# A change to a kernel

A Trainium2 kernel in Tile. Each change is traced through the code before it is run; then its result is given, and at the end why.

## The inputs

From the reference program:

~~~python
D_MODEL = 1024
BATCH = 1
SEQ = 1024
DEPTH = 1
NSA_HEADS = 8
NSA_KV_HEADS = 2
NSA_GROUP = NSA_HEADS // NSA_KV_HEADS
HEAD_DIM = 64
CMP_BLOCK = 32
CMP_STRIDE = 16
CMP_HIDDEN = 256
SEL_BLOCK = 64
SEL_TOPK = 8
WINDOW = 256
WIN_QBLOCK = 128
FORCE_SCORE = 1.0e4
RET_HEADS = 4
RET_QK_DIM = 64
RET_V_DIM = 128
RET_CHUNK = 128
D_FF = 4 * D_MODEL
ROPE_THETA = 10000.0
EPS = 1e-6
NEG_INF = -1.0e30
NSA_Q_DIM = NSA_HEADS * HEAD_DIM
NSA_KV_DIM = NSA_KV_HEADS * HEAD_DIM
NSA_GATE_DIM = 3 * NSA_HEADS
RET_QK_WIDTH = RET_HEADS * RET_QK_DIM
RET_V_WIDTH = RET_HEADS * RET_V_DIM
MIX_WIDTH = NSA_Q_DIM + RET_V_WIDTH
IN_SIZES = [NSA_Q_DIM, NSA_KV_DIM, NSA_KV_DIM, NSA_KV_DIM, NSA_KV_DIM, NSA_KV_DIM, NSA_KV_DIM,
            NSA_GATE_DIM, RET_QK_WIDTH, RET_QK_WIDTH, RET_V_WIDTH, RET_V_WIDTH]
IN_WIDTH = sum(IN_SIZES)
kernel_name = "hybrid_nsa_retention_sqrelu"
_drawn_inputs = setup_inputs
def setup_inputs(seed: int = 0) -> dict:
    key = jax.random.key(seed)
    ks = jax.random.split(key, 16)
    nrm = lambda k, shape, s: jax.random.normal(k, shape, jnp.float32) * s
    L = DEPTH
    return {
        "x": nrm(ks[0], (BATCH, SEQ, D_MODEL), 1.0),
        "ln1_w": 1.0 + nrm(ks[1], (L, D_MODEL), 0.02),
        "w_in": nrm(ks[2], (L, D_MODEL, IN_WIDTH), D_MODEL ** -0.5),
        "q_norm_w": 1.0 + nrm(ks[3], (L, HEAD_DIM), 0.02),
        "k_norm_w": 1.0 + nrm(ks[4], (L, 3, HEAD_DIM), 0.02),
        "cmp_pe_k": nrm(ks[5], (L, CMP_BLOCK, HEAD_DIM), 0.02),
        "cmp_pe_v": nrm(ks[6], (L, CMP_BLOCK, HEAD_DIM), 0.02),
        "cmp_wk1": nrm(ks[7], (L, CMP_BLOCK * HEAD_DIM, CMP_HIDDEN), (CMP_BLOCK * HEAD_DIM) ** -0.5),
        "cmp_wk2": nrm(ks[8], (L, CMP_HIDDEN, HEAD_DIM), CMP_HIDDEN ** -0.5),
        "cmp_wv1": nrm(ks[9], (L, CMP_BLOCK * HEAD_DIM, CMP_HIDDEN), (CMP_BLOCK * HEAD_DIM) ** -0.5),
        "cmp_wv2": nrm(ks[10], (L, CMP_HIDDEN, HEAD_DIM), CMP_HIDDEN ** -0.5),
        "ret_norm_w": 1.0 + nrm(ks[11], (L, RET_HEADS, RET_V_DIM), 0.02),
        "w_out": nrm(ks[12], (L, MIX_WIDTH, D_MODEL), MIX_WIDTH ** -0.5),
        "ln2_w": 1.0 + nrm(ks[13], (L, D_MODEL), 0.02),
        "w_up": nrm(ks[14], (L, D_MODEL, D_FF), D_MODEL ** -0.5),
        "w_down": nrm(ks[15], (L, D_FF, D_MODEL), D_FF ** -0.5),
    }
def setup_inputs(seed=0):
    import zlib
    import numpy as np
    out = dict(_drawn_inputs(seed))
    spreads = {}
    factors = {'ln1_w': 2.973,
     'q_norm_w': 8.0,
     'k_norm_w': 8.0,
     'cmp_pe_k': 26.662,
     'cmp_pe_v': 64.0,
     'ret_norm_w': 6.565,
     'ln2_w': 9.545}
    for name, (base, spread) in spreads.items():
        noise = np.random.default_rng([zlib.crc32(name.encode()), seed]).standard_normal(out[name].shape)
        drawn = base * np.exp(spread * noise) if base else spread * noise
        out[name] = __import__('jax').numpy.asarray(drawn.astype(out[name].dtype))
    for name, factor in factors.items():
        out[name] = (out[name] * factor).astype(out[name].dtype)
    return out
~~~

## The kernel

This version passes the check below. Parts that the changes do not touch are left out, as marked.

~~~python
import itertools
import math
from contextlib import ExitStack, nullcontext
import numpy as np
import concourse.bass as bass
import concourse.tile as tile
from concourse import mybir
from concourse._compat import with_exitstack
F32 = mybir.dt.float32
F32R = mybir.dt.float32r
I32 = mybir.dt.int32
AF = mybir.ActivationFunctionType
ALU = mybir.AluOpType
AX = mybir.AxisListType
PSUM = bass.MemoryType.PSUM
DRAM = bass.MemoryType.DRAM
S = 1024
D = 1024
NK = 8
NH = 8
NT = 8
FF = 4096
EPS = 1e-6
BIG = 1.0e30
WBUF, RBUF, XBUF, VBUF, PBUF, TBUF = 6, 2, 6, 2, 5, 4
SB, WOR, RL, RT = 3, 2, 5, 3
CR, RR, RR2, RATE = 0.5, 0.7, 1.0, [0.85, 0.6, 0.45, 0.4, 0.5, 0.6, 0.55, 0.4, 1.0]
BANKS = {"A1": [0, 1, 2, 3, 4], "M1": [5, 6], "C1": [7], "S2": [5, 6, 7], "T2": [0, 1, 2], "O2": [3], "A2": [4],
         "S3": [5, 6], "M3": [0, 1, 2], "A3": [4, 7, 3], "A4": [4, 7, 3, 5, 6, 2], "R4": [0, 1], "UX": [0, 1, 2], "UY": [3, 4, 7], "UZ": [5, 6], "DX": [2, 0, 1], "DY": [3, 4], "DZ": [5, 6, 7]}
PIECES = ["C", "KW", "Q0", "Q1", "RQ", "RK", "RVA", "RVB", "RG0", "RG1"]
TAB = {"C": 0, "KW": 1, "Q0": 1, "Q1": 1, "RQ": 2, "RK": 3}
WCOL = {"C": 16, "KW": 18, "Q0": 20, "Q1": 20}
RETW = 22
NVEC = 26
def weave(main, side, ratio):
    due = 0.0
    for _ in main:
        due += ratio
        while due >= 1.0:
            due -= 1.0
            if next(side, "end") == "end":
                due = -1e9
    for _ in side:
        pass
def blend(a, b, side, ratio):
    due = 0.0
    while True:
        x, y = next(a, "end"), next(b, "end")
        if x == "end" and y == "end":
            return
        due += ratio
        while due >= 1.0:
            due -= 1.0
            next(side, None)
def alternate(a, b):
    while True:
        x, y = next(a, "end"), next(b, "end")
        if x == "end" and y == "end":
            return
        yield
def staggered(gens):
    old = iter(())
    for g in gens:
        for step in g:
            yield
            if step == "tail":
                break
            next(old, None)
        yield from old
        old = g
    yield from old
def chain(*gens):
    for g in gens:
        yield from g
@with_exitstack
def hybrid_layer(ctx, tc, xT, x, wfm, wv, vecs, pe, w1, w2, w_out, w_up, w_down,
                 ident_d, bones_d, tabs, cmask_d, cau_d, win_d, tri_d, rowm_d, selc_d, out):
    nc = tc.nc
    dram = ctx.enter_context(tc.tile_pool(name="dram", bufs=1, space=DRAM))
    top = ctx.enter_context(tc.tile_pool(name="top", bufs=1))
    cst = ctx.enter_context(tc.tile_pool(name="cst", side="right", bufs=1))
    anchor = []
    def paced():
        return tc.issue_after(anchor[0]) if anchor else nullcontext()
    banks = ctx.enter_context(tc.tile_pool(name="banks", reuse_waits="tile", bufs=1, space=PSUM))
    class Ring:
        def widen(self):
            self.banks = itertools.cycle(BANKS["A2"] + BANKS["S2"][:2])
        def __init__(self, name):
            self.banks = itertools.cycle(BANKS[name])
        def tile(self, shape, dtype, name, tag=None):
            return banks.tile(shape, dtype, name=name, tag=f"bank{next(self.banks)}")
    def const(name, src, shape, pool):
        t = pool.tile(shape, F32, name=name)
        nc.gpsimd.dma_start(t, src)
        return t
    vec = top.tile([128, NVEC], F32, name="vec")
    nc.sync.dma_start(vec, vecs)
    ones = top.tile([128, 128], F32, name="ones")
    nc.vector.memset(ones, 1.0)
    dC = dram.tile([128, 2, 2, S + 64], F32R, name="dC")
    dK = dram.tile([128, 2, 2, S], F32R, name="dK")
    dQ = [dram.tile([128, 2, 2, S], F32R, name=f"dQ{g}") for g in range(2)]
    dRQ = dram.tile([128, 2, 2, S], F32R, name="dRQ")
    dRK = dram.tile([128, 2, 2, S], F32R, name="dRK")
    dRV = [dram.tile([NT, 128, 2, 2, 128], F32R, name=f"dRV{j}") for j in range(2)]
    dRG = [dram.tile([NT, 128, 2, 128], F32, name=f"dRG{j}") for j in range(2)]
    dV = dram.tile([NT, 128, 4, 2, 64], F32R, name="dV")
    dH = [dram.tile([128, S], F32, name=f"dH{o}") for o in range(NK)]
    dU = [[dram.tile([128, 2, 512], F32R, name=f"dU{p}{n}") for n in range(7)] for p in range(16)]
    dMix = [dram.tile([128, 2, S], F32R, name=f"dMix{j}") for j in range(4)]
    r1 = cst.tile([128, NT + 56], F32, name="r1")[:, :NT]
    r1sq = cst.tile([128, NT], F32, name="r1sq")
    nr1 = cst.tile([128, NT], F32, name="nr1")
    r1sq64 = cst.tile([128, NT], F32, name="r1sq64")
    gates = cst.tile([128, NT, 24], F32, name="gates")
    kcy = cst.tile([128, 2, 2, 64], F32R, name="kcy")
    vcs = [cst.tile([128, 2, 2, 64], F32R, name=f"vcs{g}") for g in range(2)]
    def head(d, h, part):
        return d[32 * h:32 * h + 32, part]
    def move(dst, src, q=None):
        return (q or nc.sync).dma_start(dst.bitcast(F32), src.bitcast(F32)).ins
    def fetch(tile, d, h, ts, swap=0):
        for part in range(2):
            at = 64 * (part ^ swap)
            move(tile[at:at + 64], head(d, h, part)[:, :, ts])
    def sub_lo(lo, src, hi, eng=nc.vector):
        eng.tensor_tensor(lo, src, hi.bitcast(F32), op=ALU.subtract)
    def rsqrt(pool, v, shape, tag):
        y = pool.tile(shape, F32, name=tag + "_y", tag=tag + "_y")
        a = pool.tile(shape, F32, name=tag + "_a", tag=tag + "_a")
        nc.vector.tensor_scalar(y.bitcast(I32), v.bitcast(I32), scalar1=-0.5, scalar2=1597463007.0,
                                op0=ALU.mult, op1=ALU.add)
        for n in range(3):
            nc.vector.tensor_tensor(a, y, y, op=ALU.mult)
            nc.vector.scalar_tensor_tensor(a, a, -0.5, v, op0=ALU.mult, op1=ALU.mult)
            nc.vector.scalar_tensor_tensor(v if n == 2 else y, a, 1.5, y, op0=ALU.add, op1=ALU.mult)
    st = ExitStack()
    xp = st.enter_context(tc.tile_pool(name="xp", reuse_waits="tile", bufs=1))
    wp = st.enter_context(tc.tile_pool(name="wp", reuse_waits="tile", bufs=WBUF))
    stage = ExitStack()
    sb = stage.enter_context(tc.tile_pool(name="sb", reuse_waits="tile", bufs=2))
    xhi = [xp.tile([128, S], F32R, name=f"xhi{k}") for k in range(NK)]
    xlo = [xp.tile([128, S], F32R, name=f"xlo{k}") for k in range(NK)]
# ... lines 145 to 147 left out
    def ahead():
        if len(chunks) < len(order):
            key = order[len(chunks)]
            chunks[key] = load_chunk(*key)
    def load_chunk(name, c):
        shape = [128, 4, 128] if name in TAB else [128, 2, 280 if name == "V" else 256]
        n = shape[1] * shape[2]
        src = wv[c] if name == "V" else wfm[PIECES.index(name), c]
        raw = wp.tile([128, 560], F32, name=f"wr_{name}{c}", tag="wraw", bufs=RBUF)
        hi = wp.tile([128, 560], F32R, name=f"wh_{name}{c}", tag="whi")
        lo = wp.tile([128, 560], F32R, name=f"wl_{name}{c}", tag="wlo")
        nc.sync.dma_start(raw[:, :n], src)
        nc.scalar.copy(hi[:, :n], raw[:, :n])
        sub_lo(lo[:, :n], raw[:, :n], hi[:, :n], nc.vector if name in ("C", "KW") else nc.gpsimd)
        return [w[:, :n].rearrange("p (k c) -> p k c", k=shape[1]) for w in (hi, lo)]
    def prep_x(k):
        raw = xr.tile([128, S], F32, name=f"xraw{k}", tag="raw")
        for h in range(2):
            ts = slice(512 * h, 512 * h + 512)
            nc.sync.dma_start(raw[:, ts], xT[k][:, ts])
            nc.scalar.activation(xhi[k][:, ts], raw[:, ts], AF.Copy, scale=vec[:, k:k + 1])
            nc.vector.scalar_tensor_tensor(xlo[k][:, ts], raw[:, ts], vec[:, k:k + 1], xhi[k][:, ts].bitcast(F32),
                                           op0=ALU.mult, op1=ALU.subtract)
        return raw
    def add_squares(k, raw, acc):
        sq = acc if k == 0 else xr.tile([128, S], F32, name=f"xsq{k}", tag="xsq", bufs=2)
        nc.scalar.activation(sq, raw, AF.Square)
        if k:
            nc.vector.tensor_tensor(acc, acc, sq, op=ALU.add)
    def stats(acc):
        ssum = pms.tile([128, NT], F32, name="ssum", tag="pt")
        for t in range(NT):
            nc.tensor.matmul(ssum[:, t:t + 1], acc[:, 128 * t:128 * t + 128], ones[:, 0:1], start=True, stop=True)
        nc.vector.tensor_scalar(r1, ssum, scalar1=1.0 / D, scalar2=EPS, op0=ALU.mult, op1=ALU.add)
        rsqrt(cst, r1, [128, NT], "r1n")
        nc.vector.tensor_tensor(r1sq, r1, r1, op=ALU.mult)
        nc.vector.tensor_scalar(nr1, r1, scalar1=-1.0, scalar2=None, op0=ALU.mult)
        nc.vector.tensor_scalar(r1sq64, r1sq, scalar1=1.0 / 64, scalar2=None, op0=ALU.mult)
    def mm3(ps, name, t, k, half):
        wh, wl = (w[:, k % 4] for w in chunks[name, 2 * t + k // 4])
        ts = slice(half * 512, half * 512 + 512)
        nc.tensor.matmul(ps, wh, xhi[k][:, ts], start=k == 0, stop=False)
        nc.tensor.matmul(ps, wh, xlo[k][:, ts], start=False, stop=False)
        nc.tensor.matmul(ps, wl, xhi[k][:, ts], start=False, stop=k == NK - 1)
    tables = {}
    def load_tables(name):
        if name in TAB:
            for half in range(2):
                if (TAB[name], half) not in tables:
                    tab = tables[TAB[name], half] = sb.tile([128, 2, 512], F32, name=f"tab_{name}{half}", tag="tab")
                    nc.sync.dma_start(tab, tabs[TAB[name], half])
    def drain_rope(name, half, pA, pB):
        t0 = half * 4
        ts = slice(half * 512, half * 512 + 512)
        tab = tables[TAB[name], half]
        cos, sin = tab[:, 0], tab[:, 1]
        t1 = sb.tile([128, 512], F32, name=f"t1_{name}{half}", tag="t1")
        t2 = sb.tile([128, 512], F32, name=f"t2_{name}{half}", tag="t2", bufs=1)
        t3 = sb.tile([128, 512], F32, name=f"t3_{name}{half}", tag="t3")
        t4 = sb.tile([128, 512], F32, name=f"t4_{name}{half}", tag="t4", bufs=1)
        if name in WCOL:
            raw = sb.tile([128, 2, 512], F32, name=f"raw_{name}{half}", tag="raw")
            sq = sb.tile([128, 2, 512], F32, name=f"sq_{name}{half}", tag="sq", bufs=1)
# ... lines 211 to 213 left out
            ss = pms.tile([128, 4, 4], F32, name=f"ss_{name}{half}", tag="pt")
# ... lines 215 to 217 left out
            s = sb.tile([128, 4, 4], F32, name=f"s_{name}{half}", tag="s")
# ... lines 219 to 227 left out
            sw = sb.tile([128, 16, 32], F32, name=f"sw_{name}{half}", tag="sw", bufs=1)
            nc.vector.tensor_copy(sw, s.rearrange("p t h -> p (t h)")[:, :, None].broadcast_to([128, 16, 32]))
            bc = pms.tile([128, 512], F32, name=f"bc_{name}{half}", tag="pt")
# ... lines 231 to 245 left out
        for j, o in ((0, t1), (1, t3)):
            stg = sb.tile([128, 2, 512], F32R, name=f"stg_{name}{half}{j}", tag="stg", bufs=SB)
# ... lines 248 to 250 left out
    def fm_piece(name, pp=None):
        load_tables(name)
        pp = pp or {}
        for t in range(2):
            for h in range(2):
                if (t, h) in pp:
                    continue
                p = pp[t, h] = pacc.tile([128, 512], F32, name=f"a_{name}{t}{h}", tag="acc")
# ... lines 259 to 267 left out
    def tm_piece(name):
        n = 280 if name == "V" else 256
        for t in range(NT):
            p = pacc.tile([128, 512], F32, name=f"a_{name}{t}", tag="acc")
# ... lines 272 to 282 left out
            if name[:2] == "RG":
                g = wp.tile([128, 2, 128], F32, name=f"g{name}{t}", tag="vs", bufs=VBUF)
# ... lines 285 to 288 left out
            stg = wp.tile([128, 512], F32R, name=f"vs{name}{t}", tag="vs", bufs=VBUF)
# ... lines 290 to 309 left out
    def compress():
        for g in range(2):
            nc.vector.memset(vcs[g].bitcast(F32), 0.0)
        w2r = cp.tile([128, 2, 2, 64], F32, name="w2r", bufs=1)
        nc.sync.dma_start(w2r, w2)
        w2h = cp.tile([128, 2, 2, 2, 64], F32R, name="w2h", bufs=1)
        w2l = cp.tile([128, 2, 2, 2, 64], F32R, name="w2l", bufs=1)
# ... lines 317 to 324 left out
        for kv in range(2):
            ext = cp.tile([128, 2, 2, S + 64], F32R, name=f"ext{kv}", tag="ext", bufs=1)
# ... lines 327 to 331 left out
            hid = cp.tile([128, 2, 2, 2, 64], F32R, name=f"hid{kv}", tag="hid", bufs=1)
            for hf in range(2):
                ps = pcp.tile([128, 2, 2, 66], F32, name=f"cps{kv}{hf}", tag="pt")
                for i in range(16):
                    if i % 4 == 0:
                        raw = cp.tile([128, 4, 128], F32, name=f"w1r{kv}{hf}{i}", tag="w1r", bufs=3)
# ... lines 338 to 341 left out
                        wh = cp.tile([128, 4, 128], F32R, name=f"w1h{kv}{hf}{i}", tag="w1h", bufs=3)
                        wl = cp.tile([128, 4, 128], F32R, name=f"w1l{kv}{hf}{i}", tag="w1l", bufs=3)
# ... lines 344 to 350 left out
                lo = cp.tile([128, 2, 66], F32, name=f"clo{kv}{hf}", tag="clo")
                pre = cp.tile([128, 2, 66], F32, name=f"cpre{kv}{hf}", tag="cpre")
                nc.scalar.copy(lo, ps[:, 1])
                nc.vector.tensor_tensor(pre, ps[:, 0], lo, op=ALU.add)
                act = cp.tile([128, 2, 64], F32, name=f"cact{kv}{hf}", tag="cact")
# ... lines 356 to 359 left out
            if kv == 0:
                ps = pcp.tile([128, 2, 64], F32, name="kcps", tag="pt")
# ... lines 362 to 366 left out
                both = cp.tile([128, 2, 64], F32R, name="kcb", bufs=1)
# ... lines 368 to 372 left out
            else:
                for g in range(2):
                    ps = pcp.tile([128, 64], F32, name=f"vcps{g}", tag="pt")
# ... lines 376 to 385 left out
    def retention(h, hf):
        half = slice(512 * hf, 512 * hf + 512)
        ry = rp.tile([128, 512], F32R, name=f"ry{h}{hf}", tag="ry", bufs=RL)
        rq = rp.tile([128, 512], F32R, name=f"rq{h}{hf}", tag="rq", bufs=RL)
        ryp = rp.tile([128, 512], F32R, name=f"ryp{h}{hf}", tag="ryp", bufs=RL)
        rv = rp.tile([128, 4, 2, 128], F32R, name=f"rv{h}{hf}", tag="rv", bufs=RL)
        rg = rp.tile([128, 4, 128], F32, name=f"rg{h}{hf}", tag="rg", bufs=RL)
# ... lines 393 to 400 left out
        if hf == 0:
            totals[h] = rp.tile([128, 128], F32, name=f"tot{h}", bufs=1)
        total = totals[h]
        yn = rp.tile([128, 4, 128], F32, name=f"yn{h}{hf}", tag="yn")
        for i in range(2):
            c, t0 = 2 * hf + i, 256 * i
            ps = psc.tile([128, 384], F32, name=f"ri{h}{c}", tag="s")
# ... lines 408 to 412 left out
            ih = rp.tile([128, 384], F32R, name=f"ih{h}{c}", tag="ih")
            il = rp.tile([128, 384], F32R, name=f"il{h}{c}", tag="il")
# ... lines 415 to 418 left out
            if c:
                sh = rp.tile([128, 2, 128], F32R, name=f"sh{h}{c}", tag="sh")
                nc.scalar.copy(sh[:, 0], total)
                sub_lo(sh[:, 1], total, sh[:, 0], nc.gpsimd)
            if c < 3:
                kd = rp.tile([128, 2, 2, 2, 64], F32R, name=f"kd{h}{c}", tag="kd")
                pt = pms.tile([128, 2, 128], F32, name=f"kp{h}{c}", tag="pt")
# ... lines 426 to 430 left out
            yc = pacc.tile([128, 2, 2, 128], F32, name=f"py{h}{c}", tag="acc")
# ... lines 432 to 442 left out
            if c < 3:
                state = pacc.tile([128, 512], F32, name=f"st{h}{c}", tag="acc")[:, :256]
# ... lines 445 to 455 left out
        bn = rp.tile([128, 4, 6], F32, name=f"bn{h}{hf}", tag="bn")
        mv = rp.tile([128, 4, 2], F32, name=f"mv{h}{hf}", tag="mv")
        v = rp.tile([128, 4], F32, name=f"vv{h}{hf}", tag="vv")
# ... lines 459 to 465 left out
        nb = rp.tile([128, 4], F32, name=f"nb{h}{hf}", tag="nb")
# ... lines 467 to 470 left out
        for _ in range(2):
            yield
        pb = pms.tile([128, 512], F32, name=f"rb{h}{hf}", tag="pt")
        for t in range(4):
            nc.tensor.transpose(pb[:, 128 * t:128 * t + 128], yn[:, t], ident)
        m2 = mixr[h, hf] = (mb if hf else ma).tile([128, 2, 512], F32R, name=f"mixr{h}{hf}", tag=f"m{h}")
# ... lines 477 to 480 left out
    def piece(name):
        return tm_piece(name) if name in ("V", "RVA", "RVB", "RG0", "RG1") else fm_piece(name)
    with ExitStack() as s1:
# ... lines 484 to 487 left out
        ps = {f: pacc.tile([128, 512], F32, name="a_%s%d%d" % f, tag="acc") for f in first}
        with tc.tile_pool(name="xr", side="right", reuse_waits="tile", bufs=XBUF) as xr:
            acc = xr.tile([128, S], F32, name="xacc", bufs=1)
# ... lines 491 to 509 left out
        pet = sb.tile([64, 2, 64], F32, name="pet", tag="t2", bufs=1)
        for kv in range(2):
            nc.sync.dma_start(pet[:, kv], pe[kv].rearrange("(j i) l -> i j l", j=2))
        peh = sb.tile([64, 2, 2, 64], F32R, name="peh", tag="t4", bufs=1)
# ... lines 514 to 518 left out
        with tc.tile_pool(name="cp", reuse_waits="tile", bufs=2) as cp:
# ... lines 520 to 522 left out
        ak = late.enter_context(tc.tile_pool(name="ak", side="right", reuse_waits="tile", bufs=3))
        ae = late.enter_context(tc.tile_pool(name="ae", side="right", reuse_waits="tile", bufs=1))
        def load_k(g, half):
            out = []
            ts = slice(512 * half, 512 * half + 512)
            for br in range(2):
                y = ak.tile([128, 512], F32R, name=f"y{br}{g}{half}", tag=f"y{br}")
                yp = ak.tile([128, 512], F32R, name=f"yp{br}{g}{half}", tag=f"yp{br}")
                fetch(y, dK, 2 * br + g, ts)
                fetch(yp, dK, 2 * br + g, ts, 1)
                out.append((y, yp))
            return out
        def load_v(g, half):
            v = ae.tile([128, 4, 2, 128], F32R, name=f"v{g}{half}", tag="v", bufs=3)
            for br in range(2):
                move(v[:, :, br], dV[4 * half:4 * half + 4, :, 2 * br + g].rearrange("t p a d -> p t (a d)"))
            return v
        def load_q(g, J):
            q = ae.tile([128, 4, 256], F32R, name=f"q{g}{J}", tag="q", bufs=2)
            for h in range(4):
                fetch(q[:, h], dQ[g], h, slice(256 * J, 256 * J + 256))
            return q
# ... lines 545 to 562 left out
    def attention(other):
        pcm, biases = {}, {}
        def compressed(g, J, q):
            bias = biases[g, J] = ap.tile([128, 2, 16], F32, name=f"sbias{g}{J}", tag="sbias")
            for u in range(2):
                t = 2 * J + u
                ps = psc.tile([128, 4, 2, 64], F32, name=f"sc{g}{t}", tag="s")
# ... lines 570 to 573 left out
                full = pcm[g, t] = ap.tile([128, 4, 64], F32, name=f"pcm{g}{t}", tag="pcm", bufs=4)
# ... lines 575 to 577 left out
                sm = ap.tile([128, 4, 4], F32, name=f"sm{g}{t}", tag="sm")
# ... lines 579 to 591 left out
                else:
                    nc.gpsimd.tensor_tensor(p, p, sm[:, 2, :, None].broadcast_to([128, 4, n]), op=ALU.mult)
                    yield
                    acc = ap.tile([128, 64], F32, name=f"pa{g}{t}", tag="pa", bufs=1)
                    sl = ap.tile([128, 16], F32, name=f"sl{g}{t}", tag="sl", bufs=1)
                    best = ap.tile([128, 8], F32, name=f"top{g}{t}", tag="top")
# ... lines 598 to 608 left out
        def scored(ps, qt, ks, c0, c1):
            for half in range(2):
                a, b = max(c0, 512 * half), min(c1, 512 * half + 512)
                if a < b:
                    for j in range(2):
                        nc.tensor.matmul(ps[:, a - c0:b - c0], qt, ks[half][j][:, a - 512 * half:b - 512 * half],
                                         start=j == 0, stop=j == 1)
        def scores(g, J, r, q, res):
            h = 4 * g + r
            ks, kw = ([keys.get((g, half), (None, None))[br] for half in range(2)] for br in range(2))
            sm = ap.tile([128, 3, 2, 2], F32, name=f"rs{J}{h}", tag="rs", bufs=4)
            mn = ap.tile([128, 2, 3], F32, name=f"mn{J}{h}", tag="mn", bufs=4)
            for u in range(2):
                t = 2 * J + u
                qt = q[:, r, u * 128:u * 128 + 128]
                buf = ap.tile([128, 1408], F32, name=f"p{J}{h}{u}", tag="p", bufs=PBUF)
                n = 128 * (t + 1)
                step = 0
                for col in range(0, n, 512):
                    w = min(512, n - col)
                    ps = psc.tile([128, 512], F32, name=f"ss{t}{h}{col}", tag="s")
# ... lines 630 to 654 left out
                ps = psc.tile([128, 512], F32, name=f"sw{t}{h}", tag="s")
# ... lines 656 to 671 left out
        def split_T(pt, w, nm):
            th = ap.tile([128, 512], F32R, name=f"th{nm}", tag="th", bufs=TBUF)
            tl = ap.tile([128, 512], F32R, name=f"tl{nm}", tag="tl", bufs=TBUF)
            nc.scalar.copy(th[:, :w], pt[:, :w])
            sub_lo(tl[:, :w], pt[:, :w], th[:, :w])
            return th, tl
        def cmp_T(g, J, rp_):
            pt = ppt.tile([128, 512], F32, name=f"ct{g}{J}{rp_}", tag="pt")
            for u in range(2):
                nc.tensor.transpose(pt[:, 128 * u:128 * u + 128],
                                    pcm[g, 2 * J + u][:, 2 * rp_:2 * rp_ + 2].rearrange("p a c -> p (a c)"), ident)
            ch = ap.tile([128, 256], F32R, name=f"ch{g}{J}{rp_}", tag="ch", bufs=1)
            cl = ap.tile([128, 256], F32R, name=f"cl{g}{J}{rp_}", tag="cl", bufs=1)
            nc.scalar.copy(ch, pt[:, :256])
            sub_lo(cl, pt[:, :256], ch)
            return ch, cl
        box = {}
        def values(g, J, r, res):
# ... lines 690 to 707 left out
            po = pov.tile([128, 256], F32, name=f"po{J}{h}", tag="o")
            todo = []
            def product():
                bank, parts, last = todo.pop(0)
                for n, (o, (kt, br, us, cols)) in enumerate(bank):
                    cs = slice(128 * us[0], 128 * us[-1] + 128)
                    end = last and n == len(bank) - 1
                    for q in parts:
                        mm = nc.tensor.matmul(po[:, cs], vals[g, kt // 4][:, kt % 4, br], q[:, o:o + 128 * len(us)],
                                              start=False, stop=end and q is parts[1])
                anchor[:] = [mm.ins]
            for i, bank in enumerate(banks):
                pt = ppt.tile([128, 512], F32, name=f"pt{J}{h}{i}", tag="pt")
# ... lines 721 to 736 left out
        def finish(J, h, po):
            hp, e = divmod(h, 2)
            if e == 0:
                box["m"] = ap.tile([128, 256], F32, name=f"mh{J}{hp}", tag="mh", bufs=1)
                box["t"] = ap.tile([128, 256], F32, name=f"mt{J}{hp}", tag="mt", bufs=1)
# ... lines 742 to 745 left out
            if e:
                m2 = ap.tile([128, 2, 256], F32R, name=f"m2{J}{hp}", tag="m2", bufs=1)
# ... lines 748 to 751 left out
        before = [iter(())] * 2
        for _ in compressed(0, 3, qs[0]):
# ... lines 754 to 773 left out
        for _ in other:
            pass
    stored, mixa, mixr, wo, hac, r2, totals = set(), {}, {}, {}, [], [], {}
    mxs = ExitStack()
    def load_wout(o, part, eng):
        raw = op.tile([128, 4, 128], F32, name=f"wor{o}{part}", tag="wor", bufs=WOR)
        nc.sync.dma_start(raw, w_out[o][:, 4 * part:4 * part + 4])
        wh = op.tile([128, 4, 128], F32R, name=f"woh{o}{part}", tag=f"woh{o}")
        wl = op.tile([128, 4, 128], F32R, name=f"wol{o}{part}", tag=f"wol{o}")
        nc.scalar.copy(wh, raw)
        sub_lo(wl, raw, wh, eng)
        wo[o, part] = wh, wl
    def load_mix(pool, hf):
        for k in range(4):
            m = mixa[k, hf] = pool.tile([128, 2, 512], F32R, name=f"mixa{k}{hf}", tag=f"m{k}")
            move(m, dMix[k][:, :, 512 * hf:512 * hf + 512])
    def product(p, o, part, mix, hf, ks=range(4)):
        wh, wl = wo[o, part]
        for k in ks:
            mh, ml = mix[k, hf][:, 0], mix[k, hf][:, 1]
            with paced():
                nc.tensor.matmul(p, wh[:, k], mh, start=k == ks[0], stop=False)
                nc.tensor.matmul(p, wh[:, k], ml, start=False, stop=False)
                nc.tensor.matmul(p, wl[:, k], mh, start=False, stop=k == ks[-1])
            yield
    def rows_a(hf):
        ts = slice(512 * hf, 512 * hf + 512)
        load_mix(mb if hf else ma, hf)
        for o in range(NK):
            p = pacc.tile([128, 512], F32, name=f"oa{o}{hf}", tag="acc")
            yield from product(p, o, 0, mixa, hf)
            nc.vector.tensor_tensor(hac[o][:, ts], p, hac[o][:, ts], op=ALU.add)
            yield
            if hf:
                load_wout(o, 1, nc.gpsimd)
            yield
    def rows_r(hf, ks=range(4), then=None, order=range(NK)):
        ts = slice(512 * hf, 512 * hf + 512)
        for o in order:
            p = pacc.tile([128, 512], F32, name=f"ob{o}{hf}{ks[0]}", tag="acc")
            yield from product(p, o, 1, mixr, hf, ks)
            nc.vector.tensor_tensor(hac[o][:, ts], p, hac[o][:, ts], op=ALU.add)
            if then:
                then(o, hf)
            yield
    def early():
        nonlocal op, ma, hs
        st.close()
        hs = ctx.enter_context(tc.tile_pool(name="hs", reuse_waits="tile", bufs=1))
        r2.append(hs.tile([128, S], F32, name="r2"))
        ma = ctx.enter_context(tc.tile_pool(name="ma", reuse_waits="tile", bufs=1))
        op = mxs.enter_context(tc.tile_pool(name="op", reuse_waits="tile", bufs=1))
        for o in range(NK):
            hac.append(hs.tile([128, S], F32, name=f"hac{o}", tag=f"hac{o}"))
# ... lines 828 to 830 left out
        while not all((k, J) in stored for k in range(4) for J in range(2)):
# ... lines 832 to 834 left out
    with ExitStack() as s1:
        ap = s1.enter_context(tc.tile_pool(name="at", side="right", reuse_waits="tile", bufs=2))
# ... lines 837 to 842 left out
    mb = mxs.enter_context(tc.tile_pool(name="mb", reuse_waits="tile", bufs=1))
    with ExitStack() as s1:
        rp = s1.enter_context(tc.tile_pool(name="rp", side="right", reuse_waits="tile", bufs=RT))
# ... lines 846 to 850 left out
    NU, NG = 16, 8
    raws = ctx.enter_context(tc.tile_pool(name="raws", side="right", reuse_waits="tile", bufs=3))
    ups = ExitStack()
    hp_ = ups.enter_context(tc.tile_pool(name="hp", side="right", reuse_waits="tile", bufs=1))
    fw = ups.enter_context(tc.tile_pool(name="fw", side="right", reuse_waits="tile", bufs=1))
    hhi = {n: [hp_.tile([128, 512], F32R, name=f"bh{n}{m}") for m in range(4)] for n in ("11", "21", "T2")}
    hlo = {"T2": [hp_.tile([128, 512], F32R, name=f"blT2{m}") for m in range(4)]}
    mas = [ma.tile([128, 2, 512], F32R, name=f"bl{k}", tag=f"m{k}") for k in range(4)]
    for i, n in enumerate(("11", "21")):
        hlo[n] = [t[:, i] for t in mas]
    def split(to, raw):
        nc.scalar.copy(to[0], raw)
        sub_lo(to[1], raw, to[0])
    def minus(out, a, b, op=ALU.subtract):
        nc.vector.tensor_tensor(out, a, b, op=op)
    def quarter(half, m, hf):
        return hac[4 * half + m][:, 512 * hf:512 * hf + 512]
    def raw_tile(nm):
        return raws.tile([128, S], F32, name=nm, tag="raw")
    def scaled(o, hf):
        ts = slice(512 * hf, 512 * hf + 512)
        nc.gpsimd.dma_start(dH[o][:, ts], hac[o][:, ts])
        nc.scalar.activation(hac[o][:, ts], hac[o][:, ts], AF.Copy, scale=vec[:, 8 + o:9 + o])
    def part(n, m):
        return hhi[n][m], hlo[n][m]
    def early_sums(m):
        t2 = fw.tile([128, 512], F32, name=f"t2{m}", tag="s", bufs=2)
        minus(quarter(0, m, 0), quarter(0, m, 1), quarter(0, m, 0))
        minus(t2, quarter(1, m, 1), quarter(0, m, 0))
        split(part("T2", m), t2)
        minus(quarter(1, m, 0), quarter(1, m, 0), t2)
    def late_sums():
        for m in range(4):
            split(part("T1", m), quarter(0, m, 0))
        for m in range(4):
            minus(quarter(0, m, 1), quarter(1, m, 1), quarter(0, m, 1))
            split(part("T3", m), quarter(0, m, 1))
        for m in range(4):
            split(part("T4", m), quarter(1, m, 0))
    slots = [itertools.chain([8, 9, 10, 11], itertools.cycle([8, 9, 10, 11, 0, 1])), itertools.cycle([0, 1, 2]),
             iter([3, 0, 1, 2, 3, 0, 1])]
# ... lines 892 to 894 left out
    def spot(name, shape=(128, 2, 512), dtype=F32R):
        pool, tag = next(spots)
        return places[pool].tile(list(shape), dtype, name=name, tag=tag)
    def operand(p, n):
        i = next(slots[max(0, p - NU + 3)])
        pool, tag = (hs, f"hac{i}") if i < 8 else (fw, f"wo{i}")
        t = pool.tile([128, 2, 512], F32R, name=f"w{n}_{p}", tag=tag)
        return t[:, 0], t[:, 1]
    wu, wr = {}, {}
    def fetch_up(p):
        if p < NU:
            wr[p] = [raw_tile(f"raw{p}{i}") for i in range(2)]
            for i, t in enumerate(wr[p]):
                nc.sync.dma_start(t, w_up[2 * p + i].rearrange("p k c -> p (k c)"))
    def blocks(p):
        return [t[:, 512 * j:512 * j + 512] for t in wr[p] for j in range(2)]
    def first_up(p):
        if p >= NU:
            return
        wu[p] = {}
        for n, t in zip(("11", "12") if p else ("11", "12", "21", "22"), blocks(p)):
            wu[p][n] = operand(p, n)
            split(wu[p][n], t)
    def sums_up(p):
        a1, a2, b1, b2 = blocks(p)
        s1 = fw.tile([128, 512], F32, name=f"s{p}", tag="s", bufs=2)
        minus(s1, b1, b2, ALU.add)
        minus(b1, a1, b1)
        minus(a1, s1, a1)
        minus(a2, a2, a1)
        del wr[p]
        for n, t in (("S2", a1), ("S1", s1), ("S3", b1), ("S4", a2), ("22", b2)):
            wu[p][n] = operand(p, n)
            split(wu[p][n], t)
    px, py_, pz = Ring("UX"), Ring("UY"), Ring("UZ")
    kept = {}
    def up(p):
        w = wu[p]
        def product(ps, wn, hn, first):
            wh, wl = w[wn]
            for m in range(4):
                cs = slice(128 * m, 128 * m + 128)
                bh, bl = part(hn, m)
                nc.tensor.matmul(ps, wh[:, cs], bh, start=first and m == 0, stop=False, skip_group_check=not first)
                nc.tensor.matmul(ps, wh[:, cs], bl, start=False, stop=False, skip_group_check=not first)
                nc.tensor.matmul(ps, wl[:, cs], bh, start=False, stop=m == 3, skip_group_check=not first)
        def temp(nm):
            return fp.tile([128, 512], F32, name=f"{nm}{p}", tag="tmp", bufs=11)
        def relu2(out, src):
            nc.scalar.activation(out, src, AF.Relu)
            nc.scalar.activation(out, out, AF.Square)
        def keep(n, t):
            if p == NU - 1:
                kept[n] = spot(f"k{n}_{p}")
                split((kept[n][:, 0], kept[n][:, 1]), t)
                return
            to = hs.tile([128, 2, 512], F32R, name=f"k{n}_{p}", tag=f"hac{next(stages[p >= NU - 3])}")
            split((to[:, 0], to[:, 1]), t)
            move(dU[p][n], to, nc.gpsimd)
        def sums(u11, u12, u22):
            minus(u11, u12, u11)
            keep(3, u11)
            minus(u12, u22, u12)
            keep(4, u12)
            minus(u22, u22, u11)
            keep(2, u22)
        def last(u21, t2):
            keep(1, u21)
            minus(u21, u21, t2)
            keep(6, u21)
        if p == 0:
            us = []
            for hf, pair in ((0, ("11", "21")), (1, ("12", "22"))):
                for i, ring in enumerate((px, py_)):
                    ps = ring.tile([128, 512], F32, name=f"pp{hf}{i}")
                    for j in range(2):
                        product(ps, f"{i + 1}{j + 1}", pair[j], j == 0)
                    us.append(temp(f"u{i}{hf}"))
                    relu2(us[-1], ps)
            yield
# ... lines 975 to 979 left out
        x = px.tile([128, 512], F32, name=f"px{p}")
        z = pz.tile([128, 512], F32, name=f"pz{p}")
# ... lines 982 to 988 left out
        y = py_.tile([128, 512], F32, name=f"py{p}")
# ... lines 990 to 1010 left out
    hr = ups.enter_context(tc.tile_pool(name="hr", side="right", reuse_waits="tile", bufs=1))
    def both(pool, n, tag):
        hhi[n] = [pool.tile([128, 512], F32R, name=f"bh{n}{m}", tag=f"h{tag}{m}") for m in range(4)]
        hlo[n] = [pool.tile([128, 512], F32R, name=f"bl{n}{m}", tag=f"l{tag}{m}") for m in range(4)]
    for n in ("12", "22"):
        both(hr, n, n)
    fetch_up(0)
    for o in range(NK):
        scaled(o, 0)
        split(part("21" if o >= 4 else "11", o % 4), quarter(o // 4, o % 4, 0))
    first_up(0)
    pacc = Ring("A4")
    def ready(o, hf):
        scaled(o, 1)
        split(part("22" if o >= 4 else "12", o % 4), quarter(o // 4, o % 4, 1))
    for _ in rows_r(1, range(1, 4), ready, (0, 4, 1, 5, 2, 6, 3, 7)):
        pass
    mxs.close()
    fp = ctx.enter_context(tc.tile_pool(name="fp", reuse_waits="tile", bufs=2))
    hq = ups.enter_context(tc.tile_pool(name="hq", side="right", reuse_waits="tile", bufs=1))
    for n in ("T1", "T4"):
        both(hq, n, n)
    def norm():
        for o in range(NK):
            h = raw_tile(f"hs{o}")
            nc.sync.dma_start(h, dH[o])
            if o == 0:
                nc.scalar.activation(r2[0], h, AF.Square)
            else:
                nc.scalar.activation(h, h, AF.Square)
                nc.vector.tensor_tensor(r2[0], r2[0], h, op=ALU.add)
            yield
        for hf in range(2):
            r = r2[0][:, 512 * hf:512 * hf + 512]
            ps = pz.tile([128, 512], F32, name=f"pr{hf}")
            nc.tensor.matmul(ps, ones, r, start=True, stop=True)
            nc.vector.tensor_scalar(r, ps, scalar1=1.0 / D, scalar2=EPS, op0=ALU.mult, op1=ALU.add)
            yield
    plain = up(0)
    next(plain)
    fetch_up(1)
    first_up(1)
# ... lines 1053 to 1056 left out
    for _ in plain:
        pass
    pairs = [(0, NU - 1)] + [(2 * g - 1, 2 * g) for g in range(1, NG)]
    def load_w(g, c, parts, q=nc.gpsimd):
        cols = slice(256 * c, 256 * c + 256)
        for k, p in enumerate(pairs[g]):
            for i, to in enumerate(parts):
                q.dma_start(to(k), w_down[2 * p + i].rearrange("p (h n) -> p h n", h=2)[:, :, cols])
    def sums_w(b):
        minus(b[3], b[4], b[6], ALU.add)
        minus(b[2], b[3], b[0])
        minus(b[4], b[0], b[4])
        minus(b[5], b[1], b[2])
    def by_half(t):
        return t.rearrange("p (q n) -> p q n", q=2)
    def first_w():
        t = [fw.tile([128, 2, 2, 256], F32, name=f"wq0{i}", tag=f"wo{8 + i}") for i in range(4)]
        load_w(0, 0, [lambda q: t[0][:, :, q], lambda q: t[1][:, :, q]], nc.sync)
        b = {n: t[i][:, j].rearrange("p q n -> p (q n)")
             for i, ns in enumerate(((0, 4), (1, 6), (3, 2), (5,))) for j, n in enumerate(ns)}
        yield
        def put(n, i=None):
            if i is None:
                w0[n] = [fp.tile([128, 512], F32R, name=f"w0{n}{j}", tag="tmp", bufs=11) for j in range(2)]
            else:
                to = hs.tile([128, 2, 512], F32R, name=f"w0{n}", tag=f"hac{i}")
                w0[n] = [to[:, 0], to[:, 1]]
            split(w0[n], b[n])
# ... lines 1085 to 1096 left out
    for p in range(1, NU):
        fetch_up(p + 1)
        ahead = first_w() if p == NU - 1 else itertools.repeat(None)
        next(ahead)
        sums_up(p)
        for _ in up(p):
            next(ahead)
        first_up(p + 1)
        if p >= 4:
            next(sums, None)
    ups.close()
    with ExitStack() as s1:
        fd = s1.enter_context(tc.tile_pool(name="fd", reuse_waits="tile", bufs=1))
        dx, dy, dz = Ring("DX"), Ring("DY"), Ring("DZ")
        def wide(n, g, c, dtype=F32R):
            return fd.tile([128, 7, 2, 256], dtype, name=f"{n}_{g}{c}", tag=n if n == "wq" else f"{n}{c}")
        parts_w = {(g, c): [wide(n, g, c) for n in ("wh", "wl")] for g, c in ((1, 0), (0, 1))}
        places["fd"], early, raw_w = fd, {}, {}
        for k in (10, 9, 8, 7, 0, 1, 2, 3, 4, 5, 6):
            if k == 8:
                raw_w[0, 1] = wide("wq", 0, 1, F32)
            early[k] = fd.tile([128, 2, 512], F32R, name=f"u{'0' if k < 7 else '1'}{k}", tag=f"u{k}")
        for _ in range(11):
            next(spots)
        early = [early[k] for k in range(11)]
        def later_w(g, c):
            wq = raw_w.pop((g, c), None) or wide("wq", g, c, F32)
            wh, wl = parts_w.pop((g, c), None) or [wide(n, g, c) for n in ("wh", "wl")]
            load_w(g, c, [lambda q: wq[:, 0:5:4, q], lambda q: wq[:, 1:7:5, q]])
            sums_w({n: wq[:, n] for n in range(7)})
            for part in (slice(0, 3), slice(3, 7)):
                split((wh[:, part], wl[:, part]), wq[:, part])
            return {n: (wh[:, n], wl[:, n]) for n in range(7)}
        def load_u(g, order):
            ops = {}
            for n in order:
                for q, p in enumerate(pairs[g]):
                    if (g, q) == (0, 1):
                        ops[n, q] = kept[n]
                        continue
                    ops[n, q] = early.pop(0) if early else spot(f"u{g}{n}{q}")
                    move(ops[n, q], dU[p][n])
            return ops
        def down(ps, ws, us, n, j, first):
            cs = slice(128 * j, 128 * j + 128)
            wh, wl = ws[n]
            for q in range(2):
                u = us[n, q]
                nc.tensor.matmul(ps, wh[:, q, cs], u[:, 0], start=first and q == 0, stop=False, skip_group_check=not first)
                nc.tensor.matmul(ps, wl[:, q, cs], u[:, 0], start=False, stop=False, skip_group_check=not first)
                nc.tensor.matmul(ps, wh[:, q, cs], u[:, 1], start=False, stop=q == 1, skip_group_check=not first)
        def add(g, ps, o, hf, first, last):
            ts = slice(512 * hf, 512 * hf + 512)
            y = ys[o][:, ts]
            if g == 0 and first:
                nc.scalar.copy(y, ps)
                return
            nc.vector.tensor_tensor(y, ps, y, op=ALU.add)
            if g == NG - 1 and last:
                nc.vector.tensor_tensor(y, y, r2[0][:, ts], op=ALU.mult)
                nc.sync.dma_start(out[o][:, ts], y)
        def residual(h, o, hf):
            ts = slice(512 * hf, 512 * hf + 512)
            minus(h[:, ts], h[:, ts], r2[0][:, ts], ALU.mult)
            minus(ys[o][:, ts], ys[o][:, ts], h[:, ts], ALU.add)
        ORDER = (0, 1, 2, 3, 4, 5, 6)
        ws = {n: [by_half(t) for t in w0[n]] for n in range(7)}
        us = load_u(0, (0, 3, 5, 2, 4, 1, 6))
        ys = [hs.tile([128, S], F32, name=f"y{o}", tag=f"hac{o}") for o in (0, 1, 4, 5, 2, 3, 6, 7)]
        ys = [ys[i] for i in (0, 1, 4, 5, 2, 3, 6, 7)]
        for g in range(NG):
            for c in range(2):
                nxt = later_w(g + c, 1 - c) if g + c < NG else None
                if c and g + 1 < NG:
                    nus = load_u(g + 1, ORDER)
                o = 2 * (g - 2) + c
                h = None
                if 0 <= o < NK:
                    h = spot(f"h{o}", (128, S), F32)
                    nc.sync.dma_start(h, dH[o])
                x, y, z = ([r.tile([128, 512], F32, name=f"{n}{g}{c}{j}") for j in range(2)]
                           for n, r in (("dx", dx), ("dy", dy), ("dz", dz)))
                for n in ORDER if g or c else (0, 3, 5, 2, 4, 1, 6):
                    ps = y if n in (3, 5) else z if n == 1 else x
                    for j in range(2):
# ... lines 1182 to 1184 left out
                        else:
                            k = 2 * c + j
                            to, hf, where = {1: (k, 0, "fl"), 2: (k, 1, "f"), 3: (k + 4, 1, "f"), 4: (k + 4, 1, "l"),
                                             5: (k, 1, "l"), 6: (k + 4, 0, "fl")}[n]
                            add(g, ps[j], to, hf, ("f" in where) if (g or c) else n in (1, 3, 5, 6), "l" in where)
                    if h is not None and n in (3, 5):
                        residual(h, o, n == 5)
                    if g == NG - 2 and n in (4, 6):
                        r = r2[0][:, 512 * c + 256 * (n == 6):][:, :256]
                        nc.vector.reciprocal(r, r)
                ws = nxt
            us = nus
_NAMES = ["xT", "x", "wfm", "wv", "vecs", "pe", "w1", "w2", "w_out", "w_up", "w_down",
          "ident", "bones", "tabs", "cmask", "cau", "winm", "tri", "rowm", "selc"]
def _constants():
    f = np.float32
    t = np.arange(S)
    inv = (10000.0 ** (-np.arange(32, dtype=np.float64) / 32)).astype(f)
    ang = t.astype(f)[:, None] * inv[None, :]
    cos, sin = np.cos(ang).T, np.sin(ang).T
    tabs = np.empty((4, 128, 2, S), f)
    tabs[1, :, 0], tabs[1, :, 1] = np.tile(cos, (4, 1)), np.tile(sin, (4, 1))
# ... lines 1207 to 1230 left out
    add = np.where(forced, 1e4, np.where(valid, 0.0, -1.0))
# ... lines 1232 to 1235 left out
def _layout(x, ln1_w, w_in, q_norm_w, k_norm_w, cmp_pe_k, cmp_pe_v, cmp_wk1, cmp_wk2, cmp_wv1, cmp_wv2,
# ... lines 1237 to 1241 left out
    def pair(starts):
        return np.concatenate([s + lo for s in starts] + [s + hi for s in starts])
# ... lines 1244 to 1249 left out
    def chunks(m):
        return m.reshape(4, 2, 128, m.shape[1]).transpose(0, 2, 1, 3).reshape(4, 128, -1)
    def columns(m):
        return m.reshape(2, 4, 128, 2, 128).transpose(3, 0, 2, 1, 4).reshape(4, 128, 512)
# ... lines 1254 to 1258 left out
    for heads in ([kn[0], kn[0], one, one], [kn[1], kn[1], kn[2], kn[2]], [qn] * 4):
        vecs.append(np.concatenate([h[:32] for h in heads])[:, None])
        vecs.append(np.concatenate([h[32:] for h in heads])[:, None])
    vecs.append(a(ret_norm_w)[0].T)
    w1 = np.stack([a(cmp_wk1)[0], a(cmp_wv1)[0]]).reshape(2, 16, 128, 2, 128).transpose(0, 3, 2, 1, 4)
    w2 = np.stack([a(cmp_wk2)[0], a(cmp_wv2)[0]]).reshape(2, 2, 128, 64).transpose(2, 0, 1, 3)
    def tiles(m):
        return m.reshape(8, 128, -1, 128).transpose(2, 1, 0, 3)
    arrs = dict(
        xT=xs.T.reshape(8, 128, S), x=xs.reshape(8, 128, D), wfm=wfm, wv=wv,
        vecs=np.concatenate(vecs, 1), pe=np.tile(np.stack([a(cmp_pe_k)[0].T, a(cmp_pe_v)[0].T]), (1, 1, 2)),
        w1=w1, w2=w2, w_out=tiles(a(w_out)[0]), w_up=tiles(a(w_up)[0]),
        w_down=a(w_down)[0].reshape(32, 128, D))
    return {k: np.ascontiguousarray(v) for k, v in arrs.items()}
def kernel(**inputs):
# ... lines 1274 to 1278 left out
    for n in _NAMES:
        feed[f"in_{n}"] = arrs[n]
        args.append(nc.dram_tensor(f"in_{n}", arrs[n].shape, mybir.dt.from_np(arrs[n].dtype),
                                   kind="ExternalInput").ap())
    args.append(nc.dram_tensor("out_0", (8, 128, S), F32, kind="ExternalOutput").ap())
# ... lines 1284 to 1289 left out
~~~

## The check

Each version is built for the chip and then run in the instruction-level simulator with its race detector on. The run must end, and the outputs must be finite and agree with the reference within bounds. A version can fail by a data race, a semaphore race, a deadlock, NaN or inf, wrong values, a read of memory that it has not written, or a refusal by the build. The simulator fills memory that was never written with NaN and refuses most reads of bytes that still belong to an earlier tile. Tile gives a tile its slot at its first write; tiles of one tag take their slots in the order in which the code first writes them, while other ready work may be reordered; a deadlock over slots is found when the kernel is built.

## Change 1, to the kernel above

~~~diff
--- before.py
+++ after.py
@@ -1153,12 +1153,17 @@
                 return
             nc.vector.tensor_tensor(y, ps, y, op=ALU.add)
             if g == NG - 1 and last:
-                nc.vector.tensor_tensor(y, y, r2[0][:, ts], op=ALU.mult)
+                nc.vector.tensor_tensor(y, y, inverse[hf], op=ALU.mult)
                 nc.sync.dma_start(out[o][:, ts], y)
-        def residual(h, o, hf):
+        def residual(o, hf):
             ts = slice(512 * hf, 512 * hf + 512)
-            minus(h[:, ts], h[:, ts], r2[0][:, ts], ALU.mult)
-            minus(ys[o][:, ts], ys[o][:, ts], h[:, ts], ALU.add)
+            h = spot(f"h{o}{hf}", (128, 512), F32)
+            nc.sync.dma_start(h, dH[o][:, ts])
+            yield
+            minus(h, h, r2[0][:, ts], ALU.mult)
+            minus(ys[o][:, ts], ys[o][:, ts], h, ALU.add)
+            yield
+        inverse, halves = [], [(o, hf) for hf in range(2) for o in range(NK)]
         ORDER = (0, 1, 2, 3, 4, 5, 6)
         ws = {n: [by_half(t) for t in w0[n]] for n in range(7)}
         us = load_u(0, (0, 3, 5, 2, 4, 1, 6))
@@ -1169,11 +1174,9 @@
                 nxt = later_w(g + c, 1 - c) if g + c < NG else None
                 if c and g + 1 < NG:
                     nus = load_u(g + 1, ORDER)
-                o = 2 * (g - 2) + c
-                h = None
-                if 0 <= o < NK:
-                    h = spot(f"h{o}", (128, S), F32)
-                    nc.sync.dma_start(h, dH[o])
+                now = [residual(*halves.pop(0)) for _ in range((2 if (2 * g + c) % 3 == 2 else 1) if 0 < g < NG - 1 else 0)]
+                for r in now:
+                    next(r)
                 x, y, z = ([r.tile([128, 512], F32, name=f"{n}{g}{c}{j}") for j in range(2)]
                            for n, r in (("dx", dx), ("dy", dy), ("dz", dz)))
                 for n in ORDER if g or c else (0, 3, 5, 2, 4, 1, 6):
@@ -1187,11 +1190,12 @@
                             to, hf, where = {1: (k, 0, "fl"), 2: (k, 1, "f"), 3: (k + 4, 1, "f"), 4: (k + 4, 1, "l"),
                                              5: (k, 1, "l"), 6: (k + 4, 0, "fl")}[n]
                             add(g, ps[j], to, hf, ("f" in where) if (g or c) else n in (1, 3, 5, 6), "l" in where)
-                    if h is not None and n in (3, 5):
-                        residual(h, o, n == 5)
-                    if g == NG - 2 and n in (4, 6):
-                        r = r2[0][:, 512 * c + 256 * (n == 6):][:, :256]
-                        nc.vector.reciprocal(r, r)
+                    for r in now[:n in (3, 5)]:
+                        next(now.pop(0))
+                    if (g, c) == (0, 1) and n in (1, 4):
+                        t = fp.tile([128, 512], F32, name=f"inv{n}", tag="tmp", bufs=11)
+                        nc.vector.reciprocal(t, r2[0][:, 512 * len(inverse):512 * len(inverse) + 512])
+                        inverse.append(t)
                 ws = nxt
             us = nus
 _NAMES = ["xT", "x", "wfm", "wv", "vecs", "pe", "w1", "w2", "w_out", "w_up", "w_down",
~~~

### Trace

1. The diff, hunk by hunk.
 - `add`: the final multiply reads `inverse[hf]` instead of `r2[0][:, ts]`.
 - `residual(o, hf)` becomes a generator. It takes a `spot` of shape (128, 512) F32, loads half of `dH[o]`, yields, does two DVE ops, and yields again.
 - `inverse, halves` are new lists; `halves` has 16 entries, all of hf 0 first.
 - The full-row `h` of groups 2..5 goes. `now` holds one or two generators in groups 1..6, each advanced once before the products.
 - After n = 3 and n = 5 one generator is advanced. Two reciprocals at (g, c) = (0, 1) write `fp` tiles of tag "tmp"; the in-place reciprocals of group 6 go.

2. Does `halves.pop(0)` run dry or leave a rest? With i = 2g + c from 2 to 13, i % 3 == 2 holds at 2, 5, 8, 11. That is 4·2 + 8·1 = 16 pops for 16 entries. The first is (0,0) and the last, at (6,1), is (7,1). The count closes.

3. Does each generator do its arithmetic once? `now[:n in (3, 5)]` is `now[:1]` or `now[:0]`, a copy, so popping inside is harmless. With one entry it is spent at n = 3; with two, the second goes at n = 5. The second `next` stops at the second `yield`, so no StopIteration arises.

4. Are the values right? r2 holds v = mean square + eps. The residual adds h·v and the end multiplies by 1/v. At (0,1), n = 1 gives `len(inverse)` 0, columns 0:512, and n = 4 gives 512:1024. `inverse[0]` and `inverse[1]` therefore match hf. r2 is no longer overwritten, so residuals up to group 6 still read v. `norm` is driven before the group loop, as far as the printed lines show; its driver is partly left out. Every ys half has its first write in group 0 before group 1's residuals. The values close.

5. Can the two "tmp" tiles block? The pool `fp` is entered on ctx, so `ups.close()` leaves it alive. The earlier holders are the `w0` pieces and temps of `up`; `w0` is last read in (0,0), since (0,1) uses `later_w(0, 1)`. The 2 KiB shape and 11 slots are unchanged. Nothing later asks for the tag. SBUF fp32 in and out is legal on VectorE. Closed.

6. Which slots do the `spot` tiles take? The definition of `spots` is left out. Printed facts: 7 `kept` tiles come first, then `for _ in range(11): next(spots)` stands for the 11 `early` tiles of `fd`. The 7 must outlive `ups.close()`; `raws` has 3 slots of "raw" and `ma` has tags m0..m3, together 7. So a lap of 18 (7 + 11) fits the printed lines; this is an inference. Count the calls from 0: kept 0..6, early 7..17, and the rest of `load_u(1)` 18..27.

7. The new sequence by hand, each tile following the one 18 earlier:
 - (1,0): h 28, 29. (1,1): `load_u(2)` 30..43, h 44. (2,0): h 45.
 - (2,1): u 46..59, h 60, 61. (3,0): h 62. (3,1): u 63..76, h 77.
 - (4,0): h 78, 79. (4,1): u 80..93, h 94. (5,0): h 95.
 - (5,1): u 96..109, h 110, 111. (6,0): h 112. (6,1): u 113..126, h 127.
 In every c = 1 chunk the h tile follows a tile of the current group's n = 6 operand: 44 after 26, 60 after 42, 77 after 59, 94 after 76, 110 after 92, 127 after 109. The load of h then waits for the n = 6 matmuls of the same chunk.

8. Is such a wait harmful? The matmuls for n = 6 write x. Before them `add` for n = 4 reads x, so they wait for that add. With k = 2c + j, n = 4 updates `ys[k + 4]` half 1. A cycle therefore needs a residual on that same piece, issued after n = 3, whose h waits for n = 6.
 - (1,1): o = 2, hf 0. n = 4 updates ys[6], ys[7]. Open chain, no cycle.
 - (2,1): o = 4, 5. This chunk updates 2, 3, 6, 7. None.
 - (3,1): o = 7, hf 0, after n = 3. n = 4 touches half 1 of ys[7], a disjoint range. None, if dependencies go by range.
 - (4,1): o = 2, hf 1. Only the n = 5 add follows it on that piece, and it reads y, which n = 6 does not write. None.
 - (5,1): o = 4, 5. None.

9. (6,1): `now` is [(7, 1)], run after n = 3 because it is alone. It performs `minus(ys[7][:, 512:], ..., h)`. Next comes n = 4, j = 1: k = 3, so `add` does `nc.vector.tensor_tensor(y, ps, y)` on ys[7], hf 1, a true read-after-write on the residual. Then n = 6, j = 1 writes x[1] after that add has read it, and reads `us[6, 0]` and `us[6, 1]`, calls 108 and 109. Tile 127 needs the place of 109. The circle is: load of h 127, release of us(6) n = 6, matmul n = 6 j = 1, add n = 4 j = 1, residual (7,1), load of h 127. Reordering ready work cannot open it, since every edge is a data or slot dependence.

10. Does the three-slot tag "raw" offer an escape? If calls 0, 1, 2 of the lap are "raw", then 126 takes the free place of h 110. 127 is left with 108 or 109, both read by the same n = 6 matmuls. If call 1 of the lap is an m tag, 109 is the only predecessor. Only another placement, such as "raw" starting at call 1, would free it; the hidden lines decide that.

11. How did the old order avoid it? Its last h was call 105, following 87, us(5) n = 6, in chunk (5,1) with o = 7. After n = 3 it treated hf 0, and hf 1 only after n = 5, that is after the n = 4 add. So the same slot wait had no edge back. This also supports range-level dependencies in step 8. The new single-entry chunk puts hf 1 at n = 3 and loses that property.

12. Weighing. Counts, arithmetic, inverse tiles and lifetimes close. The one fault is the slot circle at (6,1), which rests on the inferred lap of 18. A cycle over slots is found when the kernel is built, before any value is compared. The forecast is a deadlock at the last residual, (7,1).

Verdict before the run: it deadlocks (chance of passing: 22 in 100).

### Result

The version deadlocked.

~~~text
DeadlockException: Deadlock detected!
Tile h71_13328 (needed by I-13329, InstDMACopy from kernel.py::1161) is waiting for a slot of tag 'raw' of pool 'raws' (bufs=3); all of that tag's slots are held by u660_13046, u661_13048, u761_13326.
Tile wh_71_13437 (needed by I-13447, InstTensorCopy from kernel.py::862) is waiting for a slot of tag 'wh1' of pool 'fd' (bufs=1); all of that tag's slots are held by wh_61_13163.
If the tiles on a line above must be live at the same time, raise bufs= for their tag or give some of them another tag.
  line 1288, in kernel: with tile.TileContext(nc, schedule_with_timeline_sim=True) as tc:
~~~

## Trying a fix

Step 9 found it: h71 is call 127, and u660, u661 and u761 are calls 108, 109 and 126 in tag 'raw'. The wh_71/wh_61 line follows from the stalled (6,1) products. Single residuals must follow n = 5, restoring step 11's order.

~~~diff
--- before.py
+++ after.py
@@ -1191,5 +1191,5 @@
                                              5: (k, 1, "l"), 6: (k + 4, 0, "fl")}[n]
                             add(g, ps[j], to, hf, ("f" in where) if (g or c) else n in (1, 3, 5, 6), "l" in where)
-                    for r in now[:n in (3, 5)]:
+                    for r in now[:n == 5 or (n == 3 and len(now) > 1)]:
                         next(now.pop(0))
                     if (g, c) == (0, 1) and n in (1, 4):
~~~

The n = 4 add on ys[7] half 1 now precedes residual (7,1), so the n = 6 matmuls can run and release u660 and u661. All 16 residuals still run once; pairs keep n = 3 and n = 5. Single h tiles live slightly longer, but their followers lie 18 calls later. No space is added. Group 7 and the value comparison remain unseen, a modest risk. Chance of passing: 88 in 100.

The patched version passed the check.

The pass confirms that the order within the chunk was the fault; the patched version was not run on a chip. The patch cures the deadlock and keeps the half-row tiles. "Single residuals must follow n = 5" is too wide: only (7, 1) in chunk (6, 1) closed a circle, yet all eight single residuals move. Seven give up their earlier place. Reordering the end of `halves` was another place to mend; no run tested it.

## Why change 1 failed

A tile of a full tag waits until a holder is released, and the holder's last reader must not depend on the waiting tile. The message gives the slot rule, and the code gives the data edges. Before the change, half 1 of o = 7 was treated after n = 5. The n = 4 `add` on that half in the same chunk therefore did not wait for the load of `h`.

On a chip. The build stops while the instructions are being ordered, so no program exists and nothing reaches a chip.

The trace in hindsight. The forecast of the trace was right, by the right cause. Step 9 decided it, and step 10 named the placement in 'raw' that the message prints. The counts of steps 7 and 11 hold as well: the 16 pops lead to call 127, and the passing kernel's last `h` is call 105. Step 7's rule that each tile follows the one 18 earlier is too narrow for the shared tag 'raw': u761, call 126, holds a slot while u660, call 108, still holds its own, as step 10 allowed.

Step 6's lap of 18 was an inference over the left-out `spots` lines, and step 10's placement was open. The message fits both. The patched version passed with the draws in the same order, which puts the fault in when the residual ran, not in the number of tiles. No second fault appeared.

To carry over. When a change moves tile draws on a rotating slot list, or moves the work that uses them, recount which live tile each new draw must wait for. Then check whether that tile's last reader depends by any path, here through an accumulator updated in place, on the work that needs the new tile.
